# A change to a kernel

A Trainium2 kernel in raw Bass. Each change is traced through the code before it is run; then its result is given, and at the end why.

## The inputs

From the reference program:

~~~python
D_MODEL = 1024
BATCH = 1
SEQ = 512
DEPTH = 2
GRID_W = 64
CTX_LEN = 256
N_MIXERS = 2
RMS_EPS = 1e-6
RW_HEAD = 64
RW_WIDTH = D_MODEL
RW_HEADS = RW_WIDTH // RW_HEAD
W_LORA = 64
A_LORA = 64
RW_IN_COLS = 4 * RW_WIDTH + 2 * (W_LORA + A_LORA)
RW_MIX_COLS = 3 * RW_WIDTH + 2 * (W_LORA + A_LORA)
GN_EPS = 64e-5
DA_HEADS = 8
DA_HEAD = 64
DA_VHEAD = 2 * DA_HEAD
DA_QW = DA_HEADS * 2 * DA_HEAD
DA_VW = DA_HEADS * DA_VHEAD
DA_GW = DA_VW
DA_IN_COLS = 2 * DA_QW + DA_VW + DA_GW
SUBLN_EPS = 1e-5
ROPE_THETA = 10000.0
ROPE_FREQS = DA_HEAD // 4
Q_BLOCK = 128
N_A = (DEPTH + 1) // 2
N_B = DEPTH // 2
EPS = 1e-6
N_MOD = 9
GROUP_W = 256
MIX_W = 4 * GROUP_W
FNET_HEADS = 4
FNET_HD = GROUP_W // FNET_HEADS
MLA_HEADS = 4
QK_NOPE = 64
QK_ROPE = 32
AXIS_ROPE = QK_ROPE // 2
V_HD = 64
Q_RANK = 192
KV_RANK = 128
ROPE_BASE = 10000.0
SGU_HEADS = 4
SGU_HD = GROUP_W // SGU_HEADS
SGU_CHUNK = 128
POOL_WINDOWS = (2, 4, 8, 16)
POOL_GROUPS = len(POOL_WINDOWS)
D_FF = 2816
OFF_F = 0
def setup_inputs(seed=0):
    out = dict(first_inputs(seed))
    for name, value in second_inputs(seed + 1).items():
        if name != "x":
            out[name + "_2"] = value
    return out
def setup_inputs(seed=0):
    import zlib
    import numpy as np
    out = dict(_drawn_inputs(seed))
    spreads = {}
    factors = {'norm_g': 6.042,
     'rw_w2': 44.588,
     'rw_a0': 7.036,
     'rw_a2': 7.198,
     'rw_gn_g': 64.0,
     'rw_gn_b': 64.0,
     'da_qn': 42.377,
     'da_kn': 49.826,
     'da_lam': 8.0,
     'da_subln': 177.336,
     'ctx_2': 64.0,
     'c_ctx_2': 20.191,
     'g_ffn1_2': 21.368,
     'g_q_2': 200.0,
     'w_uq_2': 10.314,
     'g_kv_2': 200.0,
     'g_sgu_2': 29.208,
     'b_sgu_2': 200.0,
     's_pool_2': 22.52,
     'g_ffn2_2': 22.216,
     'rw_kk': 6.877,
     'b_ada_2': 8.0,
     'w13_ffn1_2': 4.157,
     'w2_ffn1_2': 4.194,
     'g_mix_2': 6.58,
     'w_in_2': 2.972,
     'w_fnet_2': 23.799,
     'w_ukv_2': 3.398,
     'w_sgu_2': 8.0,
     'w_pool_2': 8.0,
     'w_out_2': 2.939,
     'w13_ffn2_2': 4.161,
     'w2_ffn2_2': 4.17}
    for name, (base, spread) in spreads.items():
        noise = np.random.default_rng([zlib.crc32(name.encode()), seed]).standard_normal(out[name].shape)
        drawn = base * np.exp(spread * noise) if base else spread * noise
        out[name] = jnp.asarray(drawn.astype(out[name].dtype))
    for name, factor in factors.items():
        out[name] = (out[name] * factor).astype(out[name].dtype)
    return out
~~~

## The kernel

This version passes the check below. Parts that the changes do not touch are left out, as marked.

~~~python
import math
from contextlib import ExitStack
import concourse.bass as bass
import numpy as np
from concourse import mybir
from concourse.alu_op_type import AluOpType as ALU
F32 = mybir.dt.float32
F32R = mybir.dt.float32r
ACT = mybir.ActivationFunctionType
AX = mybir.AxisListType.X
P = 128
D = 1024
# ... lines 13 to 17 left out
CH = 64
NCH = T // CH
# ... lines 20 to 23 left out
FT = D_FF // P
# ... lines 25 to 30 left out
LATC = LAT // CH
# ... lines 32 to 35 left out
def constant_tables():
    t = {}
    row, col = np.arange(P)[:, None], np.arange(P)[None, :]
    t["ident"] = (row == col).astype(np.float32)
    t["head_ones"] = (row // HD == col // HD).astype(np.float32)
# ... lines 41 to 53 left out
def wkv_tables():
    t = {}
    row, col = np.arange(P)[:, None] % CH, np.arange(CH)[None, :]
    f = lambda ms: np.concatenate(ms, 1).astype(np.float32)
    def level(n):
        low = (row // (2 * n) == col // (2 * n)) & (row % (2 * n) >= n) & (col % (2 * n) < n)
        up = (col // (2 * n) == row // (2 * n)) & (col % (2 * n) >= n) & (row % (2 * n) < n)
        return up, low
    up1, low1 = level(1)
    t["mask_kb"] = f([col > row, col >= row, row > col, row >= col])
    t["mask_bb"] = -f([up1, col >= row, low1, row >= col])
    t["levels"] = f([m for n in INV_LEVELS for m in level(n)])
    t["eye"] = f([row == col])
    t["chunk_reset"] = np.tile((np.arange(T) % CH != 0).astype(np.float32), (P, 1))
# ... lines 68 to 89 left out
    for name, L in (("dft_lat", LAT), ("dft_ctx", CTX)):
# ... lines 91 to 93 left out
        both = np.stack([np.cos(a) * s, -np.sin(a) * s], 0).reshape(2, L // P, P, L)
# ... lines 95 to 97 left out
        for c0, L in BOTH:
# ... lines 99 to 104 left out
    out, at = {}, 0
# ... lines 106 to 121 left out
SIGNALS = (
    "ada_columns_taken", "ada_row_copied0", "ada_row_done0", "ada_tile_out0", "ada_transposed0", "ada_w_ready0",
    "ada_w_ready1", "am_done", "am_masked", "as_done", "as_ready", "attn_ready", "attn_t_ready", "attn_t_ready_act",
# ... lines 125 to 129 left out
    "lam_loaded", "lam_ready", "lam_row", "lam_sums", "latents_copied", "latents_done", "log_decay_ready",
# ... lines 131 to 142 left out
    "w_ready0", "w_ready1", "x_ready", "xz_done", "y2_done", "y2_ready", "y_done", "y_ready", "z_done", "z_masked",
)
SHARED = {
# ... lines 146 to 155 left out
    "half_gate_ready": "am_done",
# ... lines 157 to 162 left out
    "silu_a_ready0": "am_masked",
# ... lines 164 to 170 left out
    "w_hi_ready0": "as_done",
    "w_lo_ready0": "as_ready",
    "wkv_consts_loaded": "scores_done",
    "x_hi_ready": "block_ready",
    "x_lo_ready": "bonus_ready",
    "x_loaded": "ada_w_ready1",
# ... lines 177 to 182 stand in the diff
    "w_sums_made": "t_ready",
    "products_copied": "x_ready",
    "products_added": "u_copied",
}
# ... lines 187 to 190 left out
    def at(self, i, k):
        return self.per * i + (self.base + k)
# ... lines 193 to 195 left out
    def mark(self, ins, sig=None):
        sig = sig or self.own
        ins.then_inc(sig.h, 1)
        self.count[sig] = self.count.get(sig, 0) + 1
        return sig
    def __call__(self, ins, sig=None):
        sig = self.mark(ins, sig)
        self.eng.wait_ge(sig.h, sig.at(self.i, self.count[sig]))
    def end(self, before={}):
        for sig, n in self.count.items():
            n -= before.get(sig, 0)
            assert n == sig.per, f"{sig.name}: {n} a turn, stated {sig.per}"
class RowNorm:
    def __init__(self, K, C, at, buf):
        self.K, self.C, self.at, self.buf = K, C, at, [b[:, 0:C] for b in buf]
        sig = K.sig
# ... lines 212 to 228 left out
    def spread(self, pe):
        pe.wait_ge(self.acc_ready.h, self.acc_ready.at(0, KT - 1))
        mm, PS, at = self.K.nc.tensor.matmul, self.K.PS, self.at
# ... lines 232 to 235 left out
        for b in range(self.C // P):
            ins = mm(PS[:, at + b * P:at + b * P + P], self.rec[:, b:b + 1].broadcast_to([P, P]), self.K.const("ident"), start=True, stop=True)
# ... lines 238 to 242 left out
class Kernel:
    def __init__(self, nc, stack, dram):
# ... lines 245 to 256 left out
        self.PS = stack.enter_context(nc.psum_tensor("banks", [P, 8 * PSUM_BANK], F32))
# ... lines 258 to 279 left out
    def prefetch(self, sp, n, src):
        sp.dma_start(self.land[n], src).then_inc(self.sig(f"w_ready{n}", 16).h, 16)
    def sig(self, name, per=1):
        s = self.signals[name]
        s.per = per
        return s
# ... lines 286 to 292 left out
        at, n = self.const_at[name]
        return self.consts[:, at:at + n]
    def par(self, name):
        at, n = PARAM_AT[name]
# ... lines 297 to 300 left out
        out, at = [], 0
# ... lines 302 to 306 left out
    def opening(self):
# ... lines 308 to 324 left out
        bank = lambda b, n=512: PS[:, b * 512:b * 512 + n]
        row_bank, turn_bank, rstd_bank = bank(6, P), bank(7, P), 4
        mm, tt = nc.tensor.matmul, nc.vector.tensor_tensor
        sig = self.sig
# ... lines 329 to 362 left out
        with nc.Block() as block:
# ... lines 364 to 372 left out
            def _(pe):
# ... lines 374 to 394 left out
                for b in range(NB):
                    ins = mm(bank(rstd_bank, T)[:, b * P:b * P + P], rec[:, b:b + 1].broadcast_to([P, P]), ident, start=True, stop=True)
# ... lines 397 to 408 left out
            def _(act):
# ... lines 410 to 413 left out
                def take_rows(n):
# ... lines 415 to 417 left out
                    nc.scalar.copy(rows[:, n % 2], row_bank).then_inc(rows_copied.h, 1)
# ... lines 419 to 432 left out
                nc.scalar.copy(U[:, 1, 1:1 + LAT], bank(2))
                nc.scalar.copy(U[:, 1, LAT + 3:T + 3], bank(3, CTX))
            @block.vector
            def _(dve):
                L = Chain(dve, own)
                def add_bias(n):
                    dve.wait_ge(turned.h, turned.at(n, 1))
                    L(tt(mods[:, 4 * n:4 * n + 4], turn_bank.rearrange("p (j c) -> p j c", c=32)[:, :, 0:2],
                         bias[:, 4 * n:4 * n + 4].unsqueeze(2).broadcast_to([P, 4, 2]), ALU.add), added)
# ... lines 442 to 454 left out
                L(nc.vector.scalar_tensor_tensor(A, scale, 1.0, gain.unsqueeze(2).broadcast_to([P, KT, 2]), ALU.add, ALU.mult), gain_ready)
# ... lines 456 to 470 left out
    def linear(self, name, x, segs, gate, C_norm, norm_at, also):
        nc, PS, X = self.nc, self.PS, self.x3(self.X)
        C, G = segs[-1][0] + segs[-1][1], 4
# ... lines 474 to 479 left out
        src = self.dram[name]
        norm_buf = [self.arena[:, 20480 + T * n:20480 + T * n + T] for n in range(3)]
        norm = RowNorm(self, C_norm, norm_at, norm_buf)
        sig, mm = self.sig, nc.tensor.matmul
# ... lines 484 to 486 left out
        bank = lambda m, c0, n: PS[:, 2 * (m % 4) * 512 + c0:2 * (m % 4) * 512 + c0 + n]
        halves = lambda k: slice(2 * k, 2 * k + 2)
        with nc.Block() as block:
            @block.sync
            def _(sp):
                for dst, from_, ready in also["first"]:
                    sp.dma_start(dst, from_).then_inc(ready.h, 16)
                for g in range(2, G):
                    sp.wait_ge(w_lo.h, w_lo.at(0, 2 + g))
                    sp.dma_start(land[g], src[g]).then_inc(w_ready[g % 2].h, 16)
# ... lines 497 to 529 left out
            def _(act):
                def split(g):
# ... lines 532 to 534 left out
                    nc.scalar.copy(WH[:, g % 2], land[g]).then_inc(w_hi.h, 1)
# ... lines 536 to 539 left out
                for k in range(KT):
                    if k % 2 == 0:
                        nc.scalar.copy(WH[:, 0, halves(k // 2)], land[0][:, halves(k // 2)]).then_inc(w_hi.h, 1)
                    nc.scalar.copy(YH[:, k], x[:, k]).then_inc(y_hi.h, 1)
# ... lines 544 to 585 left out
    def ffn(self, layer, which, segs, m, gain, tag, following):
        nc, PS, X = self.nc, self.PS, self.x3(self.X)
        C = segs[-1][0] + segs[-1][1]
# ... lines 589 to 658 left out
        tt, stt, mm = nc.vector.tensor_tensor, nc.vector.scalar_tensor_tensor, nc.tensor.matmul
        bank = lambda b, n=H: PS[:, b * 512:b * 512 + n]
        spans = [(0, C)] if C <= 512 else [(0, H), (H, H)]
        sig = self.sig
# ... lines 663 to 676 left out
        def raw(q):
# ... lines 678 to 683 left out
        with nc.Block() as block:
            @block.sync
            def _(sp):
                for n, (kind, u, j) in list(enumerate(loads))[2:]:
                    sp.wait_ge(wlo.h, wlo.at(0, last_slot[n - 2] + 1))
                    if kind == "g":
                        src = self.dram[f"w13_{which}"][layer, u // (FT // 2), u % (FT // 2)].rearrange("p k n -> p (k n)")
                    else:
                        src = self.dram[f"w2_{which}"][layer, 2 * u + j]
                    sp.dma_start(land[n % 2], src).then_inc(w_ready[n % 2].h, 16)
                if following:
                    sp.wait_ge(wlo.h, wlo.at(0, Q))
                for n, src in enumerate(following):
                    self.prefetch(sp, n, src)
# ... lines 698 to 774 left out
            def _(act):
                def split(q):
# ... lines 777 to 784 left out
                    nc.scalar.copy(SH[:, q % RING], raw(q)).then_inc(whi.h, 1)
                def gate_half(u, h, src):
                    if u >= 2:
                        act.wait_ge(glo.h, glo.at(0, u - 1))
                    nc.scalar.activation(SG[u % 2][:, h * H:h * H + H], src, ACT.Silu).then_inc(sil_ready.h, 1)
                def g_high(u):
# ... lines 791 to 794 left out
                    nc.scalar.copy(GH[:, u % GR], SG[u % 2]).then_inc(ghi.h, 1)
                def x_sums(at):
                    act.wait_ge(sums_made.h, sums_made.at(0, at + 1))
                    if at < 4:
                        nc.scalar.copy(AH[:, S1:S4 + 1, at], X123).then_inc(sums_hi.h, 1)
                    else:
                        act.wait_ge(slot_done.h, slot_done.at(0, ended("g", PLAIN - 1, 3)))
                        nc.scalar.copy(AH[:, S3], F4[:, :, 0:H]).then_inc(sums_hi.h, 1)
                def copy_product(u, x):
                    nc.scalar.copy(x, bank(bank_no("g", u, 0))).then_inc(copied.h, 1)
# ... lines 805 to 844 left out
                for k in range(KT):
# ... lines 846 to 851 left out
                    nc.scalar.copy(pair_of(AH, k), halves(F[k])).then_inc(hi_ready.h, 1)
# ... lines 853 to 862 left out
            def _(dve):
                def split(q):
# ... lines 865 to 868 left out
                    tt(SL[:, q % RING], raw(q), SH[:, q % RING].bitcast(F32), ALU.subtract).then_inc(wlo.h, 1)
                    if not strassen or part not in (P1, P2, P5, P7):
                        return
                    b11, b21, _, b12, _, _, b22 = [raw(begin[kind, u] + x) for x in range(7)]
# ... lines 873 to 939 left out
                stt(A, scale, 1.0, gain.unsqueeze(2).broadcast_to([P, KT, 2]), ALU.add, ALU.mult).then_inc(gain_ready.h, 1)
# ... lines 941 to 1009 left out
    def rwkv(self):
# ... lines 1011 to 1014 left out
        mask_kb, mask_bb = self.const("mask_kb"), self.const("mask_bb").rearrange("p (x n) -> p x n", n=CH)
        levels = self.const("levels").rearrange("p (l n) -> p l n", n=2 * CH)
        two = lambda ap: ap.rearrange("p (d n) -> p d n", d=2)
        chunks = lambda ap: ap.rearrange("p (c n) -> p c n", n=CH)
# ... lines 1019 to 1022 left out
        KR = a[6].rearrange("p (w d n) -> p w d n", w=2, n=T)
        Kt, Rt, kb, bb = KR[:, 0], KR[:, 1], two(a[7]), two(a[8])
# ... lines 1025 to 1039 left out
        MK = [t.rearrange("p (b h d w n) -> p b h d w n", b=3, h=2, d=2, w=2) for t in (MK0, MK1)]
        XR = [t.rearrange("p (b d w h n) -> p b d w h n", b=3, d=2, w=2, h=2) for t in (XR0, XR1)]
# ... lines 1042 to 1051 left out
        bank = lambda b, n=512: PS[:, b * 512:b * 512 + n]
        banks2 = lambda b: PS[:, b * 512:b * 512 + 1024].rearrange("p (h n) -> p h n", n=512)
        half = lambda x: slice(HD * x, HD * x + HD)
        tok = lambda ch: slice(ch * CH, ch * CH + CH)
        bds = [(b, d) for b in range(3) for d in range(2)]
        tiles = [(x, y) for x in range(2) for y in range(2)]
        sig = self.sig
        w_ready, lw_ready, pads, more_ready = sig("pair_w_ready", 16), sig("lora_w_ready", 16), sig("pads_zeroed"), sig("pair_params_ready")
        proj_done, u_copied, gate_ready = sig("proj_done", 4), sig("u_copied", 3), sig("gate_silu_ready")
        lora_done, rates_ready, fac_ready = sig("lora_done", 4), sig("rates_ready", 4), sig("rate_gains_ready", 2)
        ls_ready, exp_ready = sig("log_decay_ready", 2), sig("exps_ready", 4)
        k_ready, r_ready, v_ready = sig("k_ready"), sig("r_ready"), sig("v_ready")
        ksq_ready, kss_done, kstd_ready = sig("k_square_ready"), sig("k_sum_done"), sig("k_norm_ready")
        krec_ready, kbc_done, kkn_ready = sig("k_rstd_ready"), sig("k_rstd_broadcast", 2), sig("k_normed")
# ... lines 1066 to 1071 stand in the diff
        hat_done, hat_ready = sig("hat_done", 4), sig("hat_ready", 4)
        g_done, g_ready = sig("g_done", 4), sig("g_ready", 2)
        y_done, y_ready, y2_done, y2_ready = sig("y_done", 4), sig("y_ready", 2), sig("y2_done", 4), sig("y2_ready", 2)
        mn_done, block_ready = sig("mn_done", 8), sig("block_ready", 2)
        o_done, o_copied, rt_ready, mk_summed = sig("o_done", 16), sig("o_copied", 2), sig("rt_ready", 2), sig("mk_summed", 2)
# ... lines 1077 to 1089 left out
        mods = self.mods[:, 32:96].rearrange("p (t c) -> p t c", c=2)
        U_in, tmp_in = self.carve(rest, [3 * 772, 772])
        U_in = U_in.rearrange("p (j n) -> p j n", n=772)
        X3 = self.x3(self.X)
        own = sig("dve_order")
        mm, tt, stt = nc.tensor.matmul, nc.vector.tensor_tensor, nc.vector.scalar_tensor_tensor
        steps = [(s, d) for s in range(1, NCH) for d in range(2)]
        am_bank = lambda e, j: 4 * e + (0, 2, 0)[j]
        K_, R_, V_, G_ = range(4)
        columns_of = {K_: 1, R_: 0, V_: 2, G_: 3}
        proj_bank = {K_: 6, R_: 4, V_: 6, G_: 4}
        lora_bank = lambda i, q: (2, 4, 2 if i else 0, 4 if i else 2)[q]
        with nc.Block() as block:
            @block.sync
            def _(sp):
# ... lines 1105 to 1113 left out
                for n in range(ADA):
# ... lines 1115 to 1118 left out
                    src = self.dram["ada_w0"][4 + n] if n < 2 else self.dram["ada_w1"][n - 2]
                    sp.dma_start(ada_w[n % 2], src).then_inc(ada_ready[n % 2].h, 16)
# ... lines 1121 to 1124 left out
            @block.gpsimd
            def _(pool):
                zero = lambda n: eps[:, 4:5].unsqueeze(2).broadcast_to([P, 3, n])
                for pad in (U[:, :, 0:1], U[:, :, LAT + 1:LAT + 3], U[:, :, T + 3:T + 4]):
# ... lines 1129 to 1136 stand in the diff
            def _(pe):
                def project(i, j):
                    b, col = proj_bank[j], columns_of[j]
                    for c0, n in BOTH:
                        for kt in range(KT):
                            ins = mm(PS[:, b * 512 + c0:b * 512 + c0 + n], Wp[:, kt, col * P:col * P + P], HN[:, kt, c0:c0 + n],
# ... lines 1143 to 1154 left out
                def head_sum(b, src, done):
                    for c0, n in BOTH:
                        ins = mm(PS[:, b * 512 + c0:b * 512 + c0 + n], blk, src[:, c0:c0 + n], start=True, stop=True)
# ... lines 1158 to 1160 left out
                def head_stats(b, src, done):
                    for n in range(NB):
                        ins = mm(bank(b)[:, 2 * n:2 * n + 2], src[:, n * P:n * P + P], blk[:, 0:P:HD], start=True, stop=True)
                    ins.then_inc(done.h, 1)
                    yield 1.3
                def broadcast(b, stat, done):
                    for n in range(NB):
                        for h in range(2):
                            ins = mm(PS[half(h), b * 512 + n * P:b * 512 + n * P + P], stat[:, 2 * n + h:2 * n + h + 1].broadcast_to([P, HD]),
# ... lines 1170 to 1173 left out
                def beside_scan(i, nxt, gn):
# ... lines 1175 to 1224 left out
                    pe.wait_ge(bsq_ready.h, bsq_ready.at(nxt, 1))
                    yield from head_sum(6, bp, bsum_done)
# ... lines 1227 to 1244 left out
                def beside_last_scan(i):
# ... lines 1246 to 1256 left out
                    yield from tile_turn(1)
                    pe.wait_ge(orec_ready.h, orec_ready.at(i - 1, 1))
                    yield from broadcast(2, orec, obc_done)
                    for n in range(2, 5):
                        yield from tile_rows(n)
                        yield from tile_turn(n)
                def first_products(i, e, j):
                    ba = am_bank(e, j)
                    for q in range(4):
                        d, src, col = q % 2, (kb, bb)[q // 2], 128 * q
                        for h, c in tiles:
                            t = tok(2 * (3 * e + j) + c)
                            ins = mm(bank(ba + h)[half(c), col:col + 2 * CH].rearrange("p (w n) -> p w n", w=2),
                                     src[half(h), d, t], KR[half(h), :, d, t], start=True, stop=True)
                            if q == 3:
                                ins.then_inc(am_done.h, 1)
                def inverse_seed(i, e):
                    for n, (b, d) in enumerate(bds):
                        for h, c in tiles:
                            t = tok(2 * (3 * e + b) + c)
                            ins = mm(bank(4 * e + 2 + h)[half(c), n * CH:n * CH + CH], Kt[half(h), d, t], bb[half(h), d, t],
                                     start=True, stop=True)
                            if n == 5:
                                ins.then_inc(as_done.h, 1)
                def level_z(i, e):
                    for n, (b, d) in enumerate(bds):
                        for c, h in tiles:
                            ins = mm(bank(4 * e + c)[half(h), n * CH:n * CH + CH], As[e][half(c), h, b, d], XR[e][half(c), b, d, 0, h],
                                     start=True, stop=True)
                            if n == 5:
                                ins.then_inc(z_done.h, 1)
                def level_t(i, e):
                    for n, (b, d) in enumerate(bds):
                        ins = nc.tensor.transpose(bank(4 * e + 2, 768)[:, n * P:n * P + P],
                                                  XR[e][:, b, d, 0].rearrange("p h n -> p (h n)"), ident)
                    ins.then_inc(t_done.h, 1)
                def level_xz(i, e):
                    for n, (b, d) in enumerate(bds):
                        for h, c in tiles:
                            ins = mm(bank(4 * e + h)[half(c), n * CH:n * CH + CH], Ts[e][half(h), b, d, c], Zs[e][half(h), c, b, d],
                                     start=True, stop=True)
                            if n == 5:
                                ins.then_inc(xz_done.h, 1)
                def time_major(i, e, b):
                    sl = slice((3 * e + b) * P, (3 * e + b + 1) * P)
                    for n, src in enumerate((Kt[:, 0, sl], Kt[:, 1, sl], v[:, sl])):
                        ins = nc.tensor.transpose(bank(4 * e + 2)[:, n * P:n * P + P], src, ident)
                    ins.then_inc(tr_done.h, 1)
                def time_major_hats(i, e, bs, bnk):
                    for m, b in enumerate(bs):
                        sl = slice((3 * e + b) * P, (3 * e + b + 1) * P)
                        for n, src in enumerate((kb[:, 0, sl], kb[:, 1, sl], bb[:, 0, sl], bb[:, 1, sl])):
                            ins = nc.tensor.transpose(bank(bnk + m)[:, n * P:n * P + P], src, ident)
                    ins.then_inc(hat_done.h, 1)
                def g_products(i, e):
                    for n, (b, d, h) in enumerate((b, d, h) for b, d in bds for h in range(2)):
                        for c in range(2):
                            ins = mm(bank(4 * e + 2, 768)[half(c), n * CH:n * CH + CH], MK[e][half(c), b, h, d, 0], Vt[e][half(c), b, h],
# ... lines 1315 to 1317 left out
                def y_products(i, e, bs, done):
                    ns = [(b, d, h) for b in bs for d in range(2) for h in range(2)]
                    for b, d, h in ns:
                        n = 4 * b + 2 * d + h
                        for c in range(2):
                            ins = mm(bank(4 * e, 1536)[half(c), n * P:n * P + P], XR[e][half(c), b, d, 0, h],
# ... lines 1324 to 1326 left out
                def transitions(i, e):
                    for n, (b, d) in enumerate(bds):
                        for c, h in tiles:
                            mm(bank(4 * e + c)[half(h), n * CH:n * CH + CH], GK[e][half(c), b, d, h, 1], kbb[e][half(c), b, 2 + d, h],
                               start=True, stop=True)
                        for c, h in tiles:
                            mm(bank(4 * e + 2 + c)[half(h), n * CH:n * CH + CH], kbb[e][half(c), b, d, h], Vt[e][half(c), b, h],
                               start=True, stop=False)
                        for c, h in tiles:
                            ins = mm(bank(4 * e + 2 + c)[half(h), n * CH:n * CH + CH], kbb[e][half(c), b, 2 + d, h],
# ... lines 1337 to 1339 left out
                def outputs(i):
                    for e in range(2):
# ... lines 1342 to 1345 left out
                        for b in range(3):
                            for c, h in tiles:
                                mm(bank(2 + c)[half(h), b * CH:b * CH + CH], Vt[e][half(c), b, h], MK[e][half(c), b, h, 0, 1],
                                   start=True, stop=False)
                            for d in range(2):
                                for c, h in tiles:
                                    ins = mm(bank(2 + c)[half(h), b * CH:b * CH + CH], GK[e][half(c), b, d, h, 0], XR[e][half(c), b, d, 1, h],
# ... lines 1353 to 1356 left out
                        for n, (b, d) in enumerate(bds):
                            for c, h in tiles:
                                ins = mm(bank(4 + c)[half(h), n * CH:n * CH + CH], GK[e][half(c), b, d, h, 1], XR[e][half(c), b, d, 1, h],
                                         start=True, stop=True)
                                if n == 5:
                                    ins.then_inc(o_done.h, 1)
                            yield 0.12
                def blocks_of(i):
                    pe.wait_ge(streams.h, streams.at(i, 1))
                    pe.wait_ge(gate_ready.h, gate_ready.at(i, 1))
                    for j in range(3):
# ... lines 1368 to 1376 stand in the diff
                            if l == 0:
                                pe.wait_ge(as_ready.h, as_ready.at(i, e + 1))
                            pe.wait_ge(x_ready.h, x_ready.at(i, 2 * l + e + 1))
                            level_z(i, e)
# ... lines 1381 to 1385 left out
                        for e in range(2):
                            pe.wait_ge(z_masked.h, z_masked.at(i, 2 * l + e + 1))
                            pe.wait_ge(t_ready.h, t_ready.at(i, 2 * l + e + 1))
                            level_xz(i, e)
# ... lines 1390 to 1395 stand in the diff
                    for e in range(2):
                        pe.wait_ge(x_ready.h, x_ready.at(i, 10 + e + 1))
                        y_products(i, e, (0, 1), y_done)
                    for e in range(2):
# ... lines 1400 to 1407 left out
                def scan_of(i, fill):
                    pe.wait_ge(block_ready.h, block_ready.at(i, 2))
                    owed = 0
                    for n, (s, d) in enumerate(steps):
# ... lines 1412 to 1414 left out
                        for h in range(2):
                            mm(bank(d)[half(h), 0:CH], Mst[half(h), to % 2, to // 2, d], Nall[half(h), before % 2, before // 2, d],
# ... lines 1417 to 1421 left out
                    for c in range(NCH):
                        ds_ = [d for d in range(2) if ORDER[d][0] != c]
                        for d in ds_:
                            before = ORDER[d][ORDER[d].index(c) - 1]
                            for h in range(2):
                                ins = mm(PS[half(h), CH * c:CH * c + CH], Nall[half(h), before % 2, before // 2, d], Rt[half(h), d, tok(c)],
# ... lines 1428 to 1453 left out
            def _(act):
                def take_rows(n):
# ... lines 1456 to 1458 left out
                    nc.scalar.copy(rows[:, n % 2], bank(6, P)).then_inc(rows_copied.h, 1)
                def take_columns(n):
                    act.wait_ge(turned.h, turned.at(n, 1))
                    nc.scalar.copy(mods[:, 4 * n:4 * n + 4], bank(7, P).rearrange("p (j c) -> p j c", c=32)[:, :, 0:2]).then_inc(cols_taken.h, 1)
# ... lines 1463 to 1473 left out
                def streams_of(i, gn):
# ... lines 1475 to 1495 left out
                    nc.scalar.activation(kstd, bank(6, 12), ACT.Sqrt, bias=eps[:, 3:4]).then_inc(kstd_ready.h, 1)
                    take_projection(i, V_)
                    act.wait_ge(proj_done.h, proj_done.at(i, 4))
                    if gn is not None:
# ... lines 1500 to 1505 stand in the diff
                    for l in range(5):
                        for e in range(2):
                            act.wait_ge(t_done.h, t_done.at(i, 2 * l + e + 1))
                            nc.scalar.copy(Ts[e].rearrange("p b d c n -> p (b d c n)"), bank(4 * e + 2, 768)).then_inc(t_ready.h, 1)
                        for e in range(2):
                            if l <= 2:
                                act.wait_ge(tr_done.h, tr_done.at(i, 2 * l + e + 1))
                                nc.scalar.copy(GK[e][:, l, :, :, 1].rearrange("p d h n -> p (d h) n"),
                                               bank(4 * e + 2, 2 * P).rearrange("p (x n) -> p x n", n=HD))
                                nc.scalar.copy(Vt[e][:, l].rearrange("p h n -> p (h n)"), bank(4 * e + 2)[:, 2 * P:3 * P]).then_inc(tm_ready.h, 1)
                            if l == 3:
                                act.wait_ge(g_done.h, g_done.at(i, 2 * e + 2))
                                nc.scalar.copy(GK[e][:, :, :, :, 0].rearrange("p b d h n -> p (b d h) n"),
                                               bank(4 * e + 2, 768).rearrange("p (x n) -> p x n", n=HD)).then_inc(g_ready.h, 1)
                    def take_hats(e, b, n, bnk, m):
                        src, dst = banks2(bnk) if n == 2 else bank(bnk).unsqueeze(1), kbb[e][:, b:b + n]
                        act.wait_ge(hat_done.h, hat_done.at(i, m))
                        act.wait_ge(xz_done.h, xz_done.at(i, 32 + 4 * e + 4))
                        nc.scalar.copy(dst[:, :, 0:2].rearrange("p b x h n -> p b (x h n)"), src[:, :, 0:2 * P])
                        nc.scalar.mul(dst[:, :, 2:4].rearrange("p b x h n -> p b (x h n)"), src[:, :, 2 * P:4 * P], -1.0).then_inc(hat_ready.h, 1)
                    for e in range(2):
                        take_hats(e, 0, 2, 4 * e + 2, e + 1)
                    for e in range(2):
                        act.wait_ge(y_done.h, y_done.at(i, 2 * e + 2))
                        nc.scalar.copy(GK[e][:, 0:2].rearrange("p b d h x n -> p (b d h x n)"), bank(4 * e, 1024)).then_inc(y_ready.h, 1)
                        take_hats(e, 2, 1, 4 * e + 3, 2 + e + 1)
                    for e in range(2):
                        act.wait_ge(o_done.h, o_done.at(i, 8 * e + 4))
                        nc.scalar.copy(Y[:, i, 3 * e * P:3 * (e + 1) * P].rearrange("p (b c n) -> p c b n", c=2, n=CH),
                                       banks2(2)[:, :, 0:192].rearrange("p c (b n) -> p c b n", n=CH)).then_inc(o_copied.h, 1)
# ... lines 1536 to 1559 left out
            def _(dve):
# ... lines 1561 to 1589 left out
                def receptance_terms(i, e, L):
                    dve.wait_ge(o_done.h, o_done.at(i, 8 * e + 8))
                    for c in range(2):
                        Rc = Rt[:, :, 3 * e * P:3 * (e + 1) * P].rearrange("p d (b c n) -> p c b d n", c=2, n=CH)[:, c]
                        L.mark(tt(Rc, Rc, banks2(4)[:, c, 0:384].rearrange("p (b d n) -> p b d n", b=3, d=2), ALU.add),
                               rt_ready if c else None)
                def beside_scan(nxt, gn, L):
# ... lines 1597 to 1630 left out
                    L(stt(bp, bp, pair[:, nxt, RKW:RKW + 1], r, ALU.mult, ALU.mult), bsq_ready)
# ... lines 1632 to 1637 left out
                    L.mark(tt(kb[:, 0], fac[:, 0], E3[:, 0], ALU.mult))
                    L.mark(tt(kb[:, 1], fac[:, 1], E3[:, 1], ALU.mult))
# ... lines 1640 to 1650 left out
                    L.mark(tt(bb[:, 0], aD[:, 0], kkn, ALU.mult))
                    yield 40
                    L(tt(bb[:, 1], aD[:, 1], kkn, ALU.mult))
                    L.mark(tt(bb[:, 0], bb[:, 0], E3[:, 0], ALU.mult))
                    yield 42
                    L.mark(tt(bb[:, 1], bb[:, 1], E3[:, 1], ALU.mult))
                    yield 44
                    dve.wait_ge(bsum_done.h, bsum_done.at(nxt, 1))
                    L(tt(bon[nxt % 2], bank(6, T), v, ALU.mult), streams)
# ... lines 1660 to 1674 left out
                    for d in range(2):
                        L.mark(tt(chunks(Rt[:, d]), chunks(r), with_own[d], ALU.mult))
                def blocks_of(i, L):
                    heads = lambda m: m.unsqueeze(1).broadcast_to([P, 2, *m.shape[1:]])
                    for j in range(3):
# ... lines 1680 to 1686 stand in the diff
                                X_ = XR[e].rearrange("p b d w h n -> p (b d) w h n")[:, :, 0]
                                L.mark(tt(X_, X_, eye.unsqueeze(1).unsqueeze(1).broadcast_to([P, 6, 2, CH]), ALU.add), x_ready)
                    for l in range(5):
                        for e in range(2):
                            dve.wait_ge(z_done.h, z_done.at(i, 4 * (2 * l + e) + 4))
                            L.mark(tt(Zs[e].rearrange("p c b d n -> p c b (d n)"), banks2(4 * e)[:, :, 0:384].rearrange("p c (b n) -> p c b n", b=3),
                                      levels[:, l].unsqueeze(1).unsqueeze(1).broadcast_to([P, 2, 3, 2 * CH]), ALU.mult), z_masked)
                        for e in range(2):
                            dve.wait_ge(xz_done.h, xz_done.at(i, 4 * (2 * l + e) + 4))
                            X_ = XR[e].rearrange("p b d w h n -> p h (b d) w n")[:, :, :, 0]
                            L.mark(tt(X_, X_, banks2(4 * e)[:, :, 0:384].rearrange("p h (x n) -> p h x n", n=CH), ALU.subtract), x_ready)
# ... lines 1698 to 1700 left out
                    for e in range(2):
                        dve.wait_ge(mn_done.h, mn_done.at(i, 4 * e + 4))
                        part = lambda t: t[:, :, 3 * e:3 * e + 3].rearrange("p c b d n -> p c (b d) n")
                        of = lambda b: banks2(b)[:, :, 0:384].rearrange("p c (x n) -> p c x n", n=CH)
                        L.mark(tt(part(Mst), of(4 * e), eye.unsqueeze(1).unsqueeze(1).broadcast_to([P, 2, 6, CH]), ALU.add))
                        ep = EPc[i % 2][:, :, 3 * e:3 * e + 3].rearrange("p c b d -> p c (b d)").unsqueeze(3).broadcast_to([P, 2, 6, CH])
                        L.mark(tt(part(Nall), of(4 * e + 2), ep, ALU.mult), block_ready)
                def scan_of(i, fill, L):
                    due = next(fill)
                    for n, (s, d) in enumerate(steps):
                        dve.wait_ge(scan_done.h, scan_done.at(i, 2 * n + 2))
                        c, b = ORDER[d][s] % 2, ORDER[d][s] // 2
                        L.mark(stt(Nall[:, c, b, d], bank(d)[:, 0:CH], EPc[i % 2][:, c, b, d:d + 1], Nall[:, c, b, d], ALU.mult, ALU.add), state_ready)
# ... lines 1714 to 1738 left out
                L(tt(mods, mods, self.par("ada_b")[:, 16:48].unsqueeze(2).broadcast_to([P, 4 * ADA, 2]), ALU.add), ada_added)
                self.advance(L.count[own], own)
        self.advance(1, pads, more_ready, shifted_in, tanh_ready, ada_added, back)
        self.advance(ADA // 2, *ada_ready)
# ... lines 1743 to 1749 stand in the diff
    def diff_attention(self, gain, shift, scale_by):
        nc, PS = self.nc, self.PS
        HN = self.x3(self.HN)
        blk, ones, ident, eps = (self.const(n) for n in ("head_ones", "ones", "ident", "eps"))
# ... lines 1754 to 1757 left out
        Yf, rope, QKf, raw, sq, VGf, Pf, attn, AT, O, On, junk, lams, ada_w, rows = self.carve(
# ... lines 1759 to 1763 left out
        raw, sq = part(raw), part(sq)
# ... lines 1765 to 1769 left out
        AT = AT.rearrange("p (s t n) -> p s t n", s=2, n=P)
# ... lines 1771 to 1777 left out
        bank = lambda b, n=512: PS[:, b * 512:b * 512 + n]
# ... lines 1779 to 1785 left out
        mm, tt, stt = nc.tensor.matmul, nc.vector.tensor_tensor, nc.vector.scalar_tensor_tensor
        sig = self.sig
        gain_ready, hat_ready, hn_ready = sig("da_gain_ready"), sig("da_hat_ready"), sig("da_normed_ready")
        lam_loaded, lam_sums, lam_exps, lam_row, lam_bc = sig("lam_loaded", 32), sig("lam_sums"), sig("lam_exps"), sig("lam_row"), sig("lam_broadcast")
# ... lines 1790 to 1804 left out
        at, n_rope = self.phase_at["rope_da"]
        with nc.Block() as block:
# ... lines 1807 to 1830 left out
            def _(pe):
# ... lines 1832 to 1866 left out
                def broadcast(b, n_blocks, first):
                    for t in range(n_blocks):
                        for c in range(2):
                            col = first + 2 * t + c
                            ins = mm(bank(b, T)[half(c), t * P:t * P + P], rec[:, col:col + 1].broadcast_to([P, HD]), ident, start=True, stop=True)
# ... lines 1872 to 1928 left out
                pe.wait_ge(lam_row.h, lam_row.at(0, 1))
# ... lines 1930 to 1985 left out
            def _(act):
                def take_rows(n):
# ... lines 1988 to 1990 left out
                    nc.scalar.copy(rows[:, n % 2], ada_bank).then_inc(rows_copied.h, 1)
                def take_columns(n):
                    act.wait_ge(turned.h, turned.at(n, 1))
                    nc.scalar.copy(mods2[:, 4 * n:4 * n + 4], ada_bank.rearrange("p (j c) -> p j c", c=32)[:, :, 0:2]).then_inc(cols_taken.h, 1)
                def take_k(i):
                    act.wait_ge(k_done.h, k_done.at(i, 1))
                    nc.scalar.activation(sq[1], bank(6, T), ACT.Square)
                    nc.scalar.copy(raw[1], bank(6, T)).then_inc(k_copied.h, 1)
                def take_q(i):
                    act.wait_ge(q_done.h, q_done.at(i, 1))
                    nc.scalar.activation(sq[0], bank(6), ACT.Square)
                    nc.scalar.copy(raw[0], bank(6)).then_inc(q_copied.h, 1)
# ... lines 2003 to 2005 left out
                def take_vg(i, t):
# ... lines 2007 to 2010 left out
                    nc.scalar.copy(VG[i % 2][:, o:o + n], bank(6 + t % 2)[:, 0:n]).then_inc(vg_copied.h, 1)
# ... lines 2012 to 2024 left out
                def take_attn(i, q):
# ... lines 2026 to 2032 left out
                    nc.scalar.copy(AT[:, q % 2].rearrange("p t n -> p (t n)"), bank(4, T)).then_inc(at_ready.h, 1)
# ... lines 2034 to 2056 left out
                act.wait_ge(lam_sums.h, lam_sums.at(0, 1))
# ... lines 2058 to 2111 left out
            def _(dve):
# ... lines 2113 to 2115 left out
                def norm_and_rope(i, L):
# ... lines 2117 to 2119 left out
                    for j, (g, b, n) in enumerate((("da_qn", 0, LAT), ("da_kn", 2, T))):
                        L(stt(QK[i % 2][j], raw[j], self.par(g), bank(b, n), ALU.mult, ALU.mult), qk_normed)
# ... lines 2122 to 2152 left out
                stt(A, scale_by, 1.0, gain.unsqueeze(2).broadcast_to([P, KT, 2]), ALU.add, ALU.mult).then_inc(gain_ready.h, 1)
# ... lines 2154 to 2227 left out
    def mixing(self, layer, last, gain, shift, scale, gate, following):
        nc, PS = self.nc, self.PS
        segs = LATENT if last else BOTH
        C = segs[-1][0] + segs[-1][1]
        nb, S = C // P, len(segs)
# ... lines 2233 to 2275 left out
        bank = lambda b, n=512: PS[:, b * 512:b * 512 + n]
        half = lambda c: slice(HD * c, HD * c + HD)
        qs = lambda qt: slice(qt * P, qt * P + P)
        mm, tt, stt = nc.tensor.matmul, nc.vector.tensor_tensor, nc.vector.scalar_tensor_tensor
# ... lines 2280 to 2294 left out
        sig = self.sig
# ... lines 2296 to 2318 left out
        with nc.Block() as block:
# ... lines 2320 to 2547 left out
            def _(act):
                def split(s):
# ... lines 2550 to 2557 left out
                    nc.scalar.copy(split_tile(s)[0], raw_tile(s)).then_inc(w_hi.h, 1)
# ... lines 2559 to 2593 left out
                nc.scalar.copy(Z[:, 2, 0:C], bank(0, C)).then_inc(z_a.h, 1)
                nc.scalar.copy(Z[:, 3], bank(2, T)).then_inc(z_a.h, 1)
# ... lines 2596 to 2604 left out
                def take_head(i):
                    b = 2 * (i % 3)
                    act.wait_ge(head_done.h, head_done.at(0, i + 1))
                    dst, src = (QH[0:96, i, 0:C], PS[0:96, b * 512:b * 512 + C]) if i < 4 else (KH[0:64, i - 4], PS[0:64, b * 512:b * 512 + T])
                    nc.scalar.copy(dst, src).then_inc(head_out.h, 1)
# ... lines 2610 to 2614 left out
                for t in range(NB):
                    act.wait_ge(v_done.h, v_done.at(0, t + 1))
                    nc.scalar.copy(Vt[:, t], bank(4 + t % 2, 256)).then_inc(v_out.h, 1)
                take_all(prep[4])
                for p in range(len(pairs)):
# ... lines 2620 to 2629 left out
                    nc.scalar.copy(AT[:, 0, ks], bank(0, T)[:, ks]).then_inc(at_a.h, 1)
# ... lines 2631 to 2634 left out
                for at, k in enumerate(out_order):
                    if k == 2:
                        act.wait_ge(o_out.h, o_out.at(0, len(pairs)))
                    nc.scalar.copy(ZH[:, k, 0:C], Z[:, OUT[k], 0:C]).then_inc(z_hi.h, 1)
# ... lines 2639 to 2788 left out
def build(nc, dram):
    with ExitStack() as stack:
        K = Kernel(nc, stack, dram)
        mods = K.mods[:, :].rearrange("p (t c) -> p t c", c=2)
        with ExitStack() as scope:
# ... lines 2794 to 2799 left out
            heads = [(K.ring[:, 4096 * i:4096 * i + 4096].rearrange("p (k n) -> p k n", n=512), dram["da_head"][i], K.sig(f"da_w_ready{i}", 16))
# ... lines 2801 to 2824 left out
def packed(i):
# ... lines 2826 to 2834 left out
    C = D
# ... lines 2836 to 2859 left out
    for src, dst in ((a["w_fnet_2"], fn), (a["w_pool_2"], pool)):
# ... lines 2861 to 2893 left out
def kernel(**inputs):
# ... lines 2895 to 2898 left out
    dram = {n: nc.dram_tensor(f"in_{n}", v.shape, F32, kind="ExternalInput").ap() for n, v in arrays.items()}
    dram["out"] = nc.dram_tensor("out_t", (P, KT, LAT), F32, kind="ExternalOutput").ap()
# ... lines 2901 to 2904 left out
~~~

## The check

Each version is built for the chip and then run in the instruction-level simulator with its race detector on. The run must end, and the outputs must be finite and agree with the reference within bounds. A version can fail by a data race, a semaphore race, a deadlock, NaN or inf, wrong values, a read of memory that it has not written, or a refusal by the build. The simulator fills memory that was never written with NaN and refuses most reads of bytes that still belong to an earlier tile.

## Change 1, to the kernel above

~~~diff
--- before.py
+++ after.py
@@ -177,6 +177,8 @@
     "da_gain_ready": "hat_done",
     "da_hat_ready": "y_done",
     "da_normed_ready": "y2_done",
+    "mk_copied": "lam_sums",
+    "mk_masked": "lam_row",
     "x_sums_made": "streams_ready",
     "x_sums_hi": "state_ready",
     "x_sums_lo": "scan_done",
@@ -1066,6 +1068,7 @@
         bsq_ready, bsum_done, streams = sig("bonus_ready"), sig("bonus_sum_done"), sig("streams_ready")
         am_done, am_masked = sig("am_done", 24), sig("am_masked", 6)
         as_done, as_ready = sig("as_done", 8), sig("as_ready", 2)
+        mk_copied, mk_masked = sig("mk_copied", 6), sig("mk_masked", 6)
         x_ready, z_done, z_masked, xz_done = sig("x_ready", 12), sig("z_done", 40), sig("z_masked", 10), sig("xz_done", 40)
         t_done, t_ready = sig("t_done", 10), sig("t_ready", 10)
         tr_done, tm_ready = sig("tr_done", 6), sig("tm_ready", 6)
@@ -1129,8 +1132,13 @@
                     ins = nc.gpsimd.tensor_tensor(pad, zero(pad.shape[2]), zero(pad.shape[2]), ALU.add)
                 ins.then_inc(pads.h, 1)
                 for i in range(PAIRS):
+                    for j in range(3):
+                        for e in range(2):
+                            raw = MK[e][:, j].rearrange("p h d w n -> p h (d w n)")
+                            pool.wait_ge(mk_copied.h, mk_copied.at(i, 2 * j + e + 1))
+                            nc.gpsimd.tensor_tensor(raw, raw, mask_kb.unsqueeze(1).broadcast_to([P, 2, 256]), ALU.mult).then_inc(mk_masked.h, 1)
                     for e in range(2):
-                        pool.wait_ge(am_masked.h, am_masked.at(i, 5 + e))
+                        pool.wait_ge(mk_masked.h, mk_masked.at(i, 5 + e))
                         both = MK[e][:, :, :, 0, 1], MK[e][:, :, :, 1, 1]
                         nc.gpsimd.tensor_tensor(both[0], both[0], both[1], ALU.add).then_inc(mk_summed.h, 1)
             @block.tensor
@@ -1368,9 +1376,11 @@
                         for e in range(2):
                             if j == 2:
                                 pe.wait_ge(am_masked.h, am_masked.at(i, e + 1))
+                                pe.wait_ge(mk_copied.h, mk_copied.at(i, e + 1))
                             first_products(i, e, j)
                     for e in range(2):
                         pe.wait_ge(am_masked.h, am_masked.at(i, 2 + e + 1))
+                        pe.wait_ge(mk_copied.h, mk_copied.at(i, 2 + e + 1))
                         inverse_seed(i, e)
                     for l in range(5):
                         for e in range(2):
@@ -1390,6 +1400,7 @@
                             if l <= 2:
                                 time_major(i, e, l)
                             if l == 3:
+                                pe.wait_ge(mk_masked.h, mk_masked.at(i, 5 + e))
                                 g_products(i, e)
                             if l == 4:
                                 time_major_hats(i, e, (0, 1), 4 * e + 2)
@@ -1500,6 +1511,10 @@
                         act.wait_ge(pair_done.h, pair_done.at(gn, 1))
                     nc.scalar.activation(Gs[i % 2], bank(4, T), ACT.Silu).then_inc(gate_ready.h, 1)
                 def blocks_of(i):
+                    for j in range(3):
+                        for e in range(2):
+                            act.wait_ge(am_done.h, am_done.at(i, 4 * (2 * j + e) + 4))
+                            nc.scalar.copy(MK[e][:, j].rearrange("p h d w n -> p h (d w n)"), banks2(am_bank(e, j))[:, :, 0:256]).then_inc(mk_copied.h, 1)
                     for e in range(2):
                         act.wait_ge(as_done.h, as_done.at(i, 4 * e + 4))
                         nc.scalar.copy(As[e].rearrange("p h b d n -> p h (b d n)"), banks2(4 * e + 2)[:, :, 0:384]).then_inc(as_ready.h, 1)
@@ -1680,7 +1695,6 @@
                         for e in range(2):
                             dve.wait_ge(am_done.h, am_done.at(i, 4 * (2 * j + e) + 4))
                             src = banks2(am_bank(e, j))
-                            L.mark(tt(MK[e][:, j].rearrange("p h d w n -> p h (d w n)"), src[:, :, 0:256], heads(mask_kb), ALU.mult))
                             L(tt(XR[e][:, j].rearrange("p d w h n -> p h (d w) n"), src[:, :, 256:512].rearrange("p h (x n) -> p h x n", n=CH),
                                  heads(mask_bb), ALU.mult), am_masked)
                             if j == 2:
@@ -1743,7 +1757,7 @@
         self.advance(ADA, rows_done, rows_copied, turned, cols_taken)
         self.advance(PAIRS, w_ready, lw_ready, proj_done, u_copied, gate_ready, lora_done, rates_ready, fac_ready, ls_ready,
                      exp_ready, k_ready, r_ready, v_ready, ksq_ready, kss_done, kstd_ready, krec_ready, kbc_done, kkn_ready,
-                     bsq_ready, bsum_done, streams, am_done, am_masked, as_done, as_ready, x_ready, z_done, z_masked, xz_done,
+                     bsq_ready, bsum_done, streams, am_done, am_masked, mk_copied, mk_masked, as_done, as_ready, x_ready, z_done, z_masked, xz_done,
                      t_done, t_ready, tr_done, tm_ready, hat_done, hat_ready, g_done, g_ready, y_done, y_ready, y2_done,
                      y2_ready, mn_done, block_ready, o_done, o_copied, rt_ready, mk_summed, scan_done, state_ready, oscan_done, o_ready,
                      osum_done, o_centred, osq_ready, ovar_done, ostd_ready, orec_ready, obc_done, o_scaled, pair_done)
~~~

### Trace

1. The hunks in order.
 - SHARED: `mk_copied` takes the semaphore of `lam_sums`, `mk_masked` that of `lam_row`.
 - Signals: both are stated at 6 a pair.
 - Pool: six in-place multiplies of `MK[e][:, j]` by `mask_kb`; the sum now waits on `mk_masked` 5+e.
 - PE `blocks_of`: added waits on `mk_copied` before the j=2 products and before `inverse_seed`; a wait on `mk_masked` before `g_products`.
 - ACT `blocks_of`: six copies from columns 0:256 of the bank pair `am_bank(e, j)` into MK.
 - DVE: the masked MK write is removed; the XR write from columns 256:512 stays.
 - `advance`: both signals are added to the PAIRS list.

2. Semaphore counts. ACT increments `mk_copied` once per (j, e), Pool increments `mk_masked` once per (j, e): 3*2 = 6, equal to the stated 6. With base B and pair i, `at(i, k)` is 6i+B+k. (j,e)=(0,0) gives 1, (1,0) gives 3, (2,1) gives 6, and pair 1 starts at 7. `am_done` gets four increments per product set, at q==3, so `4*(2*j+e)+4` is 4, 8, 12, 16, 20, 24 against the stated 24.

3. Can the shared semaphores meet another increment? `lam_sums` and `lam_row` stand in SIGNALS as their own entries. Their printed uses are in `diff_attention`, which waits `at(0, 1)` in another Block. The added names in `advance` move the base by 6*PAIRS, so the attention wait is one past the last rwkv count. Parts of SHARED are left out, so another alias onto these two cannot be excluded there; no printed line shows one. Within rwkv each has a single incrementing engine.

4. PSUM reuse for j=2. Banks: e=0 gives 0/1, 2/3, 0/1; e=1 gives 4/5, 6/7, 4/5. At (2,0) PE writes banks 0 and 1, last read as (0,0) by DVE (`am_masked` 1) and ACT (`mk_copied` 1). The waits are `e + 1` on both: 1 and 1. For e=1 both are 2, which is (0,1). Closed.

5. `inverse_seed` writes 4e+2 and 4e+3, held by j=1. Those reads are number 3 for e=0 and 4 for e=1. `at(i, 2 + e + 1)` gives 3 and 4 on both signals. Closed.

6. `level_z` at l=0 writes banks 4e and 4e+1, which hold the j=2 products. No `mk_copied` wait was added there; can it overwrite what ACT still reads? PE waits `as_ready.at(i, e + 1)`. ACT issues all six MK copies before the first As copy, and the Trainium skill's TensorE page describes ACT as strict FIFO. The increment rides on the As copy, so copies 5 and 6 precede it. DVE's XR read precedes its `x_ready` mark. `level_t` into 4e+2 must follow the As read as before; its waits are in left-out lines, but its banks were no new ACT source after j=1, and those reads precede `inverse_seed`. Closed.

7. ACT and DVE on one bank. Both wait for the same `am_done` count; then ACT reads columns 0:256 and DVE columns 256:512 of the same pair of banks, with nothing ordering one against the other. The data does not conflict: both are reads, at disjoint columns. On the chip, however, the Trainium skill's PSUM page counts two engines reading one bank and quadrant together as a collision, reads included. Whether the check's simulator raises this for two reads is not shown by any printed line. Ordinary race detection needs a write. This stays open as a risk, not a certain failure.

8. MK written by ACT and then by Pool. Pool waits `mk_copied` 2j+e+1 before each multiply: 1, 2, ..., 6, the number of that tile. `raw` is [P, 2, 256]; `mask_kb` is four 64-column blocks, 256 wide, broadcast to [P, 2, 256]. All operands are SBUF, so Pool's ban on PSUM is kept, and an in-place `tensor_tensor` on MK already stands there in the sum. The ACT source `banks2(...)[:, :, 0:256]` is also [P, 2, 256].

9. Is `mask_kb` loaded when Pool reads it? Pool waits ACT, ACT waits `am_done`, and PE reached that after `streams.at(i, 1)` from DVE. The constants come with `chunk_reset` in `wkv_tables`, which belongs to the stream work on DVE before that point; the exact load wait is left out. The chain orders Pool after whatever DVE waited for.

10. Readers of MK. The Pool sum waits `mk_masked` 5+e: e=0's last tile (2,0) is number 5, e=1's (2,1) is number 6. The wait also covers the warning about consecutive Pool instructions, although the partitions stay on the same core. `g_products` at l=3 reads `MK[e][..., 0]` and waits for the same numbers. The sum writes d=0, w=1 only, so it does not touch the w=0 columns that `g_products` may be reading. `outputs` reads `MK[..., 0, 1]`; its waits at 1342 to 1345 are left out, but it needed `mk_summed` already, and that now follows the mask. `level_z`, `level_xz` and `transitions` print no MK operand.

11. Next pair: can ACT overwrite MK while `outputs(i)` reads it? ACT's copy waits `am_done` of pair i+1, issued by PE after pair i's outputs, and the skill has MATMULs completing in program order. Pool's sum for pair i precedes outputs through `mk_summed`. A middle pair and the last follow the same path.

12. Deadlock. PE issues (0,0) to (1,1) with no new wait, then needs `mk_copied` 1. ACT needs only `am_done` 4 for it, and PE has already waited `gate_ready.at(i, 1)`, printed as the last instruction of ACT's `streams_of`. ACT then reaches As after six copies; PE needs `mk_copied` 3 before seeding, which needs `am_done` 12, already issued. Pool depends on ACT alone. At l=3 PE needs Pool's sixth multiply; Pool waits on nothing of PE's later work. ACT's outer order of calls is left out. No cycle in the printed lines.

13. DVE after the removal. The dropped `L.mark` incremented `own` only. The next waits come from `L`'s counted values, and the end advances by `L.count[own]`, so the number adjusts itself. The XR write still marks `am_masked`, 6 a pair, and L still waits for it. No remaining DVE line printed in `blocks_of` reads MK.

14. Values. A copy followed by a multiply by 0 or 1 gives what the single masked multiply gave, from the same PSUM numbers; any overflow would have met the same zero before. The memory is the existing MK carve, so no space is added.

15. Weighing. Counts, bank reuse, readers and the next-pair write all close. The riskiest new access is ACT's j=2 copy from banks 4e and 4e+1 before `level_z`, closed by `pe.wait_ge(as_ready.h, as_ready.at(i, e + 1))`. The one open point is the concurrent ACT and DVE reads of one bank in step 7, a hazard on silicon that a detector of races may leave alone. The forecast is a pass, with a bank conflict as the main alternative.

Verdict before the run: it passes the check (chance of passing: 76 in 100).

### Result

The version failed with a data race.

~~~text
PsumBankConflict: PSUM bank conflict (core 0): Activation READ(banks) and the earlier DVE READ(banks) both use PSUM bank 0, partitions 0-31, and nothing orders them: the earlier instruction is DVE instruction #82 and engine Activation is only synchronized with DVE instructions through #81.
Prior Instruction I-13273 : DVE TensorTensor wait:S[am_done]>=5 out=[dt.float32@arena_first_set+19968:[[25216, 128], [64, 2], [128, 4], [1, 64]]] in=[dt.float32@banks_set+256:[[4096, 128], [512, 2], [1, 256]], dt.float32@wkv_consts_set+256:[[1984, 128], [0, 2], [1, 256]]] op=AluOpType.mult  update:S[am_masked]++1
Current Instruction I-12234 : ACT TensorCopy wait:S[am_done]>=5 out=[dt.float32@arena_first_set+16896:[[25216, 128], [1, 512]]] in=[dt.float32@banks_set:[[4096, 128], [512, 2], [1, 256]]]  update:S[lam_sums]++1
~~~

## Trying a fix

Step 7 found this: the two in=[banks] reads on bank 0 are its pair. ACT's I-12234 and DVE's I-13273 share `am_done`>=5; DVE #82 lies beyond ACT's #81. Waiting for `am_masked` number 2*j+e+1 before each of the six copies orders every pair.

~~~diff
--- before.py
+++ after.py
@@ -1515,4 +1515,5 @@
                         for e in range(2):
                             act.wait_ge(am_done.h, am_done.at(i, 4 * (2 * j + e) + 4))
+                            act.wait_ge(am_masked.h, am_masked.at(i, 2 * j + e + 1))
                             nc.scalar.copy(MK[e][:, j].rearrange("p h d w n -> p h (d w n)"), banks2(am_bank(e, j))[:, :, 0:256]).then_inc(mk_copied.h, 1)
                     for e in range(2):
~~~

DVE's XR read marks `am_masked` once per tile, six a pair, so 1 to 6 match ACT's loop. DVE needs only `am_done` for tiles 1 to 4, and PE's j=2 products need `mk_copied` 1 and 2, both reachable: no cycle. Counts and space stay. A second fault may be hidden in Pool's new accesses or the two shared semaphores, whose other uses are partly left out; a pass is likely. Chance of passing: 84 in 100.

The patched version passed the check.

The run confirms that `am_masked` number 2*j+e+1 before each ACT copy closes the conflict; the patched version was not run on a chip. The patch cures the fault and keeps the copies on ACT and the masking on Pool. ACT's copy of a tile can no longer run beside or before DVE's read of that tile. That the new wait closes no cycle also rests on the order in which ACT and DVE call their parts, which is left out; the run bears it out. The opposite order, DVE waiting on `mk_copied` before its XR read, would close it as well, but was not tried.

## Why change 1 failed

The deciding rule is in the message and in the Trainium skill's PSUM page: two engines may not use one bank and quadrant at once, reads against reads and disjoint columns included. Before the change DVE read both column halves, one instruction after the other. On a chip the kernel goes wrong where the reads overlap: the page measured error 1004 and wrong data for colliding ScalarE and VectorE reads.

The trace in hindsight. Step 7 reached the fault and then discounted it with "Ordinary race detection needs a write", an assumption that no printed line supports. The page that it cites includes reads against reads, and the result counts such a pair as a data race. The two identical `am_done.at(i, 4 * (2 * j + e) + 4)` waits left the order open on every schedule, so step 15 should have made this the expected outcome, not the main alternative to a pass.

The counts in steps 2, 4, 5 and 10 recount correctly.

To carry over. When part of a PSUM evacuation moves to a second engine, check that the two engines' reads fall in different banks (or quadrants) or are ordered by a semaphore; disjoint columns and the absence of a write do not help.
